# A change to a kernel

A Trainium2 kernel in Tile for eight cores. Each change is traced through the code before it is run; then its result is given, and at the end why.

## The inputs

From the reference program:

~~~python
D_MODEL = 1024
BATCH = 1
SEQ = 512
DEPTH = 1
PLE_DIM = 256
GLA_HEADS = 4
GLA_DK = D_MODEL // 8
GLA_DV = D_MODEL // 4
GLA_GATE_RANK = 16
GLA_GATE_TAU = 16.0
GLA_CHUNK = 64
MOBA_HEADS = 8
MOBA_DH = D_MODEL // 8
MOBA_BLOCK = 256
MOBA_TOPK = 3
MOBA_QCHUNK = 32
D_FF = 4 * D_MODEL
EPS = 1e-6
IN_SPLITS = (
    GLA_HEADS * GLA_DK,
    GLA_HEADS * GLA_DK,
    GLA_HEADS * GLA_DV,
    GLA_GATE_RANK,
    GLA_HEADS * GLA_DV,
    MOBA_HEADS * MOBA_DH,
    MOBA_HEADS * MOBA_DH,
    MOBA_HEADS * MOBA_DH,
    D_MODEL,
    D_MODEL,
)
N_IN = sum(IN_SPLITS)
kernel_name = 'hybrid_gla_moba_gated_block'
_drawn_inputs = setup_float32
def setup_float32(seed: int = 0) -> dict:
    key = jax.random.key(0)
    ks = jax.random.split(key, 20)
    def nrm(k, shape, fan_in, scale=1.0):
        return jax.random.normal(k, shape, jnp.float32) * (scale * fan_in ** -0.5)
    def gain(k, shape):
        return 1.0 + 0.05 * jax.random.normal(k, shape, jnp.float32)
    return {
        'x': jax.random.normal(ks[0], (BATCH, SEQ, D_MODEL), jnp.float32),
        'p': jax.random.normal(ks[1], (DEPTH, BATCH, SEQ, PLE_DIM), jnp.float32),
        'norm_mix': gain(ks[2], (DEPTH, D_MODEL)),
        'w_in': nrm(ks[3], (DEPTH, D_MODEL, N_IN), D_MODEL),
        'gla_gate_w2': nrm(ks[4], (DEPTH, GLA_GATE_RANK, GLA_HEADS * GLA_DK), GLA_GATE_RANK),
        'gla_gate_b': 0.1 * jax.random.normal(ks[5], (DEPTH, GLA_HEADS * GLA_DK), jnp.float32),
        'gla_out_norm': gain(ks[6], (DEPTH, GLA_HEADS, GLA_DV)),
        'moba_q_norm': gain(ks[7], (DEPTH, MOBA_DH)),
        'moba_k_norm': gain(ks[8], (DEPTH, MOBA_DH)),
        'w_branch_a': nrm(ks[9], (DEPTH, GLA_HEADS * GLA_DV, D_MODEL), GLA_HEADS * GLA_DV),
        'w_branch_b': nrm(ks[10], (DEPTH, MOBA_HEADS * MOBA_DH, D_MODEL), MOBA_HEADS * MOBA_DH),
        'w_out': nrm(ks[11], (DEPTH, D_MODEL, D_MODEL), D_MODEL, 0.5),
        'norm_mlp': gain(ks[12], (DEPTH, D_MODEL)),
        'w_up': nrm(ks[13], (DEPTH, D_MODEL, D_FF), D_MODEL),
        'w_down': nrm(ks[14], (DEPTH, D_FF, D_MODEL), D_FF, 0.5),
        'norm_ple': gain(ks[15], (DEPTH, D_MODEL)),
        'w_ple_gate': nrm(ks[16], (DEPTH, D_MODEL, D_MODEL), D_MODEL),
        'w_ple': nrm(ks[17], (DEPTH, PLE_DIM, D_MODEL), PLE_DIM, 0.5),
    }
def setup_float32(seed=0):
    import zlib
    import numpy as np
    out = dict(_drawn_inputs(seed))
    spreads = {}
    factors = {'norm_mix': 3.034,
     'gla_gate_w2': 3.316,
     'gla_gate_b': 7.771,
     'gla_out_norm': 6.732,
     'moba_q_norm': 8.0,
     'moba_k_norm': 8.0,
     'norm_ple': 200.0,
     'norm_mlp': 7.497,
     'p': 5.672,
     'w_ple_gate': 8.0,
     'w_ple': 5.676}
    for name, (base, spread) in spreads.items():
        noise = np.random.default_rng([zlib.crc32(name.encode()), seed]).standard_normal(out[name].shape)
        drawn = base * np.exp(spread * noise) if base else spread * noise
        out[name] = __import__('jax').numpy.asarray(drawn.astype(out[name].dtype))
    for name, factor in factors.items():
        out[name] = (out[name] * factor).astype(out[name].dtype)
    return out
def setup_inputs():
    return {k: jnp.asarray(v).astype(jnp.bfloat16) for k, v in setup_float32(0).items()}
~~~

## The kernel

This version passes the check below.

~~~python
from contextlib import ExitStack
import numpy as np
from concourse import mybir
import concourse.bass as bass
from concourse.libnrt import get_dma_mask_from_physical, logical_to_physical_core_id
BF = mybir.dt.bfloat16
FH = mybir.dt.float16
F32 = mybir.dt.float32
AF = mybir.ActivationFunctionType
ALU = mybir.AluOpType
C8 = ("core_a", "core_b", "hbm")
EPS = 1e-6
PLE_SCALE = 2.0 ** -5
UP = ((0,), (1,), (2, 3), (4, 5), (6, 7))
OUT = ((0, 128), (128, 192), (320, 192))
DOWN = ((0, 1), (2, 3), (4, 5), (6,), (7,))
def input_shard_spec():
    return {
        "p": (None, None, C8, None),
        "gla_gate_w2": (None, None, ("core_a", "core_b")),
        "gla_gate_b": (None, ("core_a", "core_b")),
        "gla_out_norm": (None, ("core_a", "core_b"), None),
        "w_branch_a": (None, None, C8),
        "w_branch_b": (None, None, C8),
        "w_up": (None, None, C8),
        "w_down": (None, C8, None),
    }
def kernel(tc, ins, outs):
    nc = tc.nc
    V, S, G, T = nc.vector, nc.scalar, nc.gpsimd, nc.tensor
    out = outs[0]
    pid = nc.partition_id()
    def nosync(later, earlier, why):
        tc.add_manual_dep(later.ins if hasattr(later, "ins") else later, (earlier.ins if hasattr(earlier, "ins") else earlier).name,
                          mybir.DependencyInfo(mybir.DependencyClass.NoSync, mybir.DependencyReason.DATA), reason=why)
    def after(later, earlier, why):
        tc.add_manual_dep(later.ins if hasattr(later, "ins") else later, (earlier.ins if hasattr(earlier, "ins") else earlier).name,
                          mybir.DependencyInfo(mybir.DependencyClass.Sync, mybir.DependencyReason.DATA), reason=why)
    with tc.sbuf_pool(name="sb", bufs=1) as pool, tc.psum_pool(name="ps", bufs=1) as pp:
        shared = dict(x1="wgk", base="wmq", sc="junk", rl="sq", xoT="wgr",
                      x1l="wga", aT="hT0", sd0="xt0", sd1="xt1", sd2="xt2", sd3="xt3", x2b="kn", x2g="qn", sq1="sqo", oe="rqk", ya="rqk", yb="rqk")
        nbufs = dict(PT=4, junk=2, rqk=2, gx=2, sq=2, P=4)
        def sb(shape, dt, name, bufs=1):
            tag = shared.get(name, name)
            return pool.tile(shape, dt, name=name, tag=tag, bufs=nbufs.get(tag, bufs))
        def bank(shape=None, dt=F32):
            return pp.tile(shape or [128, 512], dt, name="bank", tag="bank", bufs=8)
        S.preload_act_table_set("natural_log_exp_and_others")
        ident = sb([128, 128], BF, "ident")
        G.memset(ident[:], 1.0)
        G.affine_select(out=ident[:], in_=ident[:], compare_op=ALU.is_equal, fill=0.0, base=0, pattern=[[-1, 128]], channel_multiplier=1)
        ones = sb([128, 128], BF, "ones")
        V.memset(ones[:], 1.0)
        x = ins["x"][0]
        vecm = sb([8, 128], BF, "vecm")
        xt = [sb([128, 1024], BF, f"xt{t}") for t in range(4)]
        for t in range(3):
            nc.sync.dma_start(out=xt[t][:], in_=x[t * 128:(t + 1) * 128, :])
            if t == 0:
                nc.sync.dma_start(out=vecm[:], in_=ins["norm_mix"].rearrange("o (k p) -> (o k) p", p=128))
        w_in = ins["w_in"][0].rearrange("(k p) c -> p k c", p=128)
        hq = pid // 2
        wlr = sb([128, 8, 16], BF, "wlr")
        def wblk(name, off, by, n=128):
            t = sb([128, 8, n], BF, name)
            nc.sync.dma_start(out=t[:], in_=w_in[:, :, bass.ds(by * n + off, n)])
            return t
        per_core = np.stack([2.0 ** (-np.arange(1, 9, dtype=np.float64)), np.arange(8) % 2], axis=1)
        slope_t = nc.inline_tensor(np.repeat(per_core[:, None, :], 128, axis=1).astype(np.float32), name="slopes_c")
        slope = sb([128, 2], F32, "slope")
        wmk = wblk("wmk", 4112, pid)
        nc.sync.dma_start(out=xt[3][:], in_=x[384:512, :])
        nc.sync.dma_start(out=wlr[:], in_=w_in[:, :, 2048:2064])
        wmq = wblk("wmq", 3088, pid)
        nc.sync.dma_start(out=slope[:], in_=slope_t[bass.ds(pid, 1), :, :].rearrange("o p c -> p (o c)"))
        wgk = wblk("wgk", 512, hq)
        wgq = wblk("wgq", 0, hq)
        wgv = wblk("wgv", 1024, hq, 256)
        wgr = wblk("wgr", 2064, hq, 256)
        wmv = wblk("wmv", 5136, pid)
        wga = wblk("wga", 6160, pid)
        wgb = wblk("wgb", 7184, pid)
        chain = []
        def paced(t, src):
            d = nc.sync.dma_start(out=t, in_=src)
            if len(chain) >= 3:
                after(d, chain[-3], "pace")
            if chain:
                nosync(d, chain[-1], "order")
            chain.append(d)
            return d
        wb = sb([128, 8, 128], BF, "wb")
        paced(wb[:], ins["w_branch_b"][0].rearrange("(k p) c -> p k c", p=128))
        wa = sb([128, 4, 256], BF, "wa")
        paced(wa[:], ins["w_branch_a"][0].rearrange("(h p i) c -> p h (i c)", p=128, i=2))
        vecl = sb([16, 128], BF, "vecl")
        for i, nme in enumerate(("norm_mlp", "norm_ple")):
            nc.sync.dma_start(out=vecl[i * 8:i * 8 + 8, :], in_=ins[nme].rearrange("o (k p) -> (o k) p", p=128))
        po = sb([64, 256], BF, "po")
        nc.sync.dma_start(out=po[:], in_=ins["p"][0, 0])
        xo = sb([64, 1024], BF, "xo")
        nc.sync.dma_start(out=xo[:], in_=x[bass.ds(pid * 64, 64), :])
        def wfull(name, key, kt, cols, split):
            t = sb([128, kt, cols], BF, name)
            src = ins[key][0].rearrange("(k p) c -> p k c", p=128)
            n = kt // split
            ds = [paced(t[:, i * n:(i + 1) * n, :], src[:, i * n:(i + 1) * n, :]) for i in range(split)]
            return t, ds
        wo = sb([128, 8, 1024], BF, "wo")
        wo_src = ins["w_out"][0].rearrange("(k p) c -> p k c", p=128)
        def load_wo(k0, k1, gate=None, n=1, cols=slice(0, 1024)):
            for k in range(k0, k1, n):
                d = paced(wo[:, k:k + n, cols], wo_src[:, k:k + n, cols])
                if gate is not None and k == k0:
                    after(d, gate, "exchange first")
        load_wo(0, 1)
        vec = sb([128, 3], BF, "vec")
        rows = [("gla_gate_b", 0, 1), ("moba_q_norm", 1, 1), ("moba_k_norm", 2, 1)]
        w2 = sb([16, 128], BF, "w2")
        G.dma_start(out=w2[:], in_=ins["gla_gate_w2"][0])
        vgo = sb([128, 2], BF, "vgo")
        G.dma_start(out=vgo[:], in_=ins["gla_out_norm"][0].rearrange("o (p i) -> p (o i)", i=2))
        for nme, r0, n in rows:
            src = ins[nme]
            src = src[:, :] if len(src.shape) == 2 else src[0]
            G.dma_start(out=vec[:, r0:r0 + n], in_=src.rearrange("o (k p) -> p (o k)", p=128))
        def const(v, name):
            t = sb([128, 1], F32, name)
            V.memset(t[:], v)
            return t
        c_one = const(1.0, "c_one")
        c_mhalf = const(-0.5, "c_mhalf")
        smask = sb([128, 4, 64], F32, "smask")
        G.memset(smask[:], 1.0)
        G.memset(smask[:, :, 0:1], 0.0)
        gmask = sb([128, 128], BF, "gmask")
        G.memset(gmask[:], 1.0)
        G.affine_select(out=gmask[:], in_=gmask[:], compare_op=ALU.is_ge, fill=0.0, base=0, pattern=[[1, 128]], channel_multiplier=-1)
        G.affine_select(out=gmask[:, 64:128], in_=gmask[:, 64:128], compare_op=ALU.is_ge, fill=0.0, base=-64, pattern=[[0, 64]], channel_multiplier=1)
        rs = sb([128, 256], BF, "rs")
        ra = [sb([128, 8, 256], FH, f"ra{i}") for i in range(2)]
        rb = [sb([128, 8, 256], FH, f"rb{i}") for i in range(2)]
        ry = sb([128, 8, 64], FH, "ry")
        rh = [sb([128, 8, len(ms_), 64], FH, f"rh{i}") for i, ms_ in enumerate(UP)]
        rd = [sb([128, 8, len(ms_), 64], BF, f"rd{i}") for i, ms_ in enumerate(DOWN)]
        rf = [sb([64 if q == 0 else 128, 1024], BF, f"rf{q}") for q in range(4)]
        recv = [rs] + ra + rb + [ry] + rh + rd + rf
        with tc.collective(replica_groups=[list(range(8))], shared_outs=[t[:] for t in recv], sems=len(recv)) as cc, ExitStack() as ctx:
            sem = {id(t): s for t, s in zip(recv, cc.sems)}
            def exchange(dst, src, kind):
                nd = len(dst.shape)
                fl = {3: lambda a: a[:], 4: lambda a: a[:].rearrange("p r a t -> p r (a t)")}
                d = fl[nd](dst)
                s = sem[id(dst)]
                if kind == "a2a":
                    cc.remote_dma_broadcast_einops(d, fl[len(src.shape)](src), remote_sem=s, rearrange="R p S f -> S p R f")
                else:
                    cc.remote_dma_broadcast_einops(d, src, remote_sem=s, repeat="R p f -> S p R f")
                cc.wait_inc(s, 16, acquire=[dst[:]])
            def peer(arm, rank):
                phys = logical_to_physical_core_id(arm.logical - arm.logical % 8 + rank, arm.node_id_4, trn_type="TRN2")
                assert phys // 8 == arm.pa.phys // 8
                return dict(pid=phys % 8, routing_id=arm.pa.rid, dma_engine_mask=get_dma_mask_from_physical(arm.pa.phys, phys))
            eng = {mybir.EngineType.PE, mybir.EngineType.Activation, mybir.EngineType.DVE, mybir.EngineType.Pool}
            ctx.enter_context(tc.manual_schedule(engines=eng))
            pwarm = bank([128, 128])
            def warm(n):
                for i in range(n):
                    T.matmul(pwarm[:], ones[:], ones[:], start=True, stop=True)
            warm(21)
            identh = sb([128, 128], FH, "identh")
            V.tensor_copy(identh[:], ident[:])
            ss = [sb([128, 1], F32, f"ss{t}") for t in range(4)]
            hT = [sb([128, 4, 512], FH, f"hT{i}") for i in range(2)]
            gmix = sb([128, 8], F32, "gmix")
            junk = [sb([128, 1024], BF, "junk", 2) for t in range(4)]
            def ss_act(t):
                S.activation(junk[t][:], xt[t][:], AF.Square, accum_out=ss[t][:])
            def ss_vec(t, e):
                e.scalar_tensor_tensor(out=junk[t][:], in0=xt[t][:], scalar=1.0, in1=xt[t][:], op0=ALU.mult, op1=ALU.mult, accum_out=ss[t][:])
            pvm = bank([128, 8], BF)
            T.transpose(pvm[:], vecm[:], ident[0:8, 0:8])
            V.tensor_copy(gmix[:], pvm[:])
            ss_act(0)
            ss_act(1)
            def xtrans(t, evict):
                pt = [bank([128, 4, 128], BF) for i in range(2)]
                for k in range(8):
                    T.transpose(pt[k // 4][:, k % 4, :], xt[t][:, k * 128:(k + 1) * 128], ident[:])
                tsl = slice(t * 128, (t + 1) * 128)
                for i in range(2):
                    if evict[i] is V:
                        V.tensor_tensor(out=hT[i][:, :, tsl], in0=pt[i][:], in1=gmix[:, i * 4:i * 4 + 4].unsqueeze(2).to_broadcast([128, 4, 128]), op=ALU.mult)
                    else:
                        for k in range(4):
                            S.activation(hT[i][:, k, tsl], pt[i][:, k, :], AF.Identity, scale=gmix[:, i * 4 + k:i * 4 + k + 1])
            def hk(k):
                return hT[k // 4][:, k % 4, :]
            pmk = bank()
            def mkproj(t, k0, k1):
                for k in range(k0, k1):
                    T.matmul(pmk[:, t * 128:(t + 1) * 128], wmk[:, k, :], hk(k)[:, t * 128:(t + 1) * 128], start=(t == 0 and k == 0), stop=(k == 7), skip_group_check=True)
            ssh = sb([128, 2], F32, "ssh")
            xtrans(0, (V, V))
            xtrans(1, (V, S))
            xtrans(2, (V, S))
            warm(14)
            ss_vec(2, V)
            mkproj(0, 0, 8)
            mkproj(1, 0, 8)
            mkproj(2, 0, 4)
            S.activation(junk[3][:, 512:1024], xt[3][:, 512:1024], AF.Square, accum_out=ssh[:, 1:2])
            V.scalar_tensor_tensor(out=junk[3][:, 0:512], in0=xt[3][:, 0:512], scalar=1.0, in1=xt[3][:, 0:512], op0=ALU.mult, op1=ALU.mult, accum_out=ssh[:, 0:1])
            xtrans(3, (V, S))
            mkproj(2, 4, 8)
            plr = bank([128, 4, 16])
            def lrproj(t):
                for k in range(8):
                    T.matmul(plr[:, t, :], hk(k)[:, t * 128:(t + 1) * 128], wlr[:, k, :], start=(t == 0 and k == 0), stop=(k == 7), skip_group_check=True)
            for t in range(3):
                lrproj(t)
            V.tensor_add(ss[3][:], ssh[:, 0:1], ssh[:, 1:2])
            mkproj(3, 0, 8)
            lrproj(3)
            lnms = sb([128, 4], F32, "lnms")
            r1 = sb([128, 4], F32, "r1")
            r2 = sb([128, 4], F32, "r2")
            ms = sb([128, 4], F32, "ms")
            for t in range(4):
                V.tensor_scalar(out=ms[:, t:t + 1], in0=ss[t][:], scalar1=1.0 / 1024, scalar2=EPS, op0=ALU.mult, op1=ALU.add)
            S.activation(lnms[:], ms[:], AF.Ln)
            S.activation(r1[:], lnms[:], AF.Exp, scale=-0.5)
            S.activation(r2[:], lnms[:], AF.Exp, scale=-1.0)
            De = sb([128, 4, 128], BF, "De")
            Dr = sb([128, 4, 128], FH, "Dr")
            for t in range(4):
                G.tensor_scalar(out=De[:, t, :], in0=ident[:], scalar1=ms[:, t:t + 1], scalar2=128 * EPS, op0=ALU.mult, op1=ALU.mult)
            for t in range(4):
                lastd = G.tensor_scalar(out=Dr[:, t, :], in0=identh[:], scalar1=r1[:, t:t + 1], scalar2=1.0, op0=ALU.mult, op1=ALU.mult)
            zt = pid % 2
            def ho(k, t=None):
                return hT[k // 4][:, k % 4, bass.ds(zt * 256, 256) if t is None else bass.ds(zt * 256 + t * 128, 128)]
            def own(a, n):
                return a[:, bass.ds(zt * n, n)]
            def proj(w, tile=None, fill=None):
                tile = tile if tile is not None else bank()
                for k in range(8):
                    T.matmul(tile[:], w[:, k, :], hk(k), start=(k == 0), stop=(k == 7))
                    if fill and k in fill:
                        fill[k]()
                return tile
            bias = sb([128, 512], F32, "bias")
            nosync(G.iota(bias[:], pattern=[[1, 512]], base=-384, channel_multiplier=-1, allow_small_or_imprecise_dtypes=True), lastd, "diagonals first")
            G.tensor_scalar(out=bias[:], in0=bias[:], scalar1=slope[:, 0:1], scalar2=-1.0, op0=ALU.mult, op1=ALU.mult)
            G.affine_select(out=bias[:], in_=bias[:], compare_op=ALU.is_ge, fill=1e30, base=384, pattern=[[-1, 512]], channel_multiplier=1)
            def sumsq(sq):
                p = bank()
                T.matmul(p[:], ones[:], sq[:], start=True, stop=True)
                return p
            gl = sb([128, 2, 16], FH, "gl")
            glrT = sb([16, 256], FH, "glrT")
            vc = sb([128, 5], F32, "vc")
            rk = sb([128, 512], F32, "rqk", 2)
            rq = sb([128, 512], F32, "rqk", 2)
            kn = sb([128, 512], FH, "kn")
            qn = sb([128, 512], FH, "qn")
            az = sb([128, 256], F32, "az")
            mz = sb([128, 256], F32, "mz")
            cz = sb([128, 256], F32, "cz")
            nqg = sb([128, 1], F32, "nqg")
            ngb = sb([128, 1], F32, "ngb")
            sqk = sb([128, 512], BF, "sq", 2)
            sqq = sb([128, 512], BF, "sq", 2)
            V.tensor_tensor(out=gl[:], in0=plr[:, bass.ds(zt * 2, 2), :], in1=own(r1, 2).unsqueeze(2).to_broadcast([128, 2, 16]), op=ALU.mult)
            def f_glrT():
                pglr = bank([16, 256], FH)
                for t in range(2):
                    T.transpose(pglr[:, t * 128:(t + 1) * 128], gl[:, t, :], identh[:])
                V.tensor_copy(glrT[:], pglr[:])
                V.tensor_copy(vc[:, 0:3], vec[:])
                V.tensor_scalar(out=nqg[:], in0=vc[:, 1:2], scalar1=-1.0, scalar2=None, op0=ALU.mult)
                V.tensor_copy(vc[:, 3:5], vgo[:])
                V.tensor_scalar(out=ngb[:], in0=vc[:, 0:1], scalar1=-1.0, scalar2=None, op0=ALU.mult)
                V.tensor_add(sqk[:], sqk[:], De[:].rearrange("p t c -> p (t c)"))
            def f_z():
                pz = bank([128, 256])
                T.matmul(pz[:], w2[:], glrT[:], start=True, stop=True)
                V.tensor_scalar(out=mz[:], in0=pz[:], scalar1=vc[:, 0:1], scalar2=0.0, op0=ALU.add, op1=ALU.min)
                V.scalar_tensor_tensor(out=az[:], in0=mz[:], scalar=2.0, in1=pz[:], op0=ALU.mult, op1=ALU.subtract)
            def f_ssk():
                p = sumsq(sqk)
                S.activation(az[:], az[:], AF.Exp, bias=ngb[:])
                S.activation(rk[:], p[:], AF.Ln, scale=1.0 / 128)
                S.activation(az[:], az[:], AF.Ln, bias=c_one[:])
            S.activation(sqk[:], pmk[:], AF.Square)
            pmq = proj(wmq, fill={1: f_glrT, 3: f_z, 4: f_ssk})
            V.tensor_sub(mz[:], mz[:], az[:])
            V.tensor_tensor_scan(out=cz[:], data0=smask[:].rearrange("p a b -> p (a b)"), data1=mz[:], initial=0.0, op0=ALU.mult, op1=ALU.add)
            S.activation(sqq[:], pmq[:], AF.Square)
            S.activation(rk[:], rk[:], AF.Exp, scale=-0.5)
            V.tensor_add(sqq[:], sqq[:], De[:].rearrange("p t c -> p (t c)"))
            eb = sb([128, 256], F32, "eb")
            enb = sb([128, 256], F32, "enb")
            dec = sb([128, 4], F32, "dec")
            dcum = sb([128, 4], F32, "dcum")
            V.memset(dcum[:, 0:1], 1.0)
            kdT = sb([128, 256], BF, "kdT")
            qdT = sb([128, 256], BF, "qdT")
            qd2 = sb([128, 4, 64], BF, "qd2")
            qc = sb([128, 4, 64], BF, "qc")
            def proj_own(w):
                tile = bank([128, 256])
                for k in range(8):
                    T.matmul(tile[:], w[:, k, :], ho(k), start=(k == 0), stop=(k == 7))
                return tile
            pk = proj_own(wgk)
            pq = bank([128, 256])
            for k in range(8):
                T.matmul(pq[:], wgq[:, k, :], ho(k), start=(k == 0), stop=(k == 7))
            vt0 = sb([128, 2, 256], FH, "vt0")
            vt1 = sb([128, 4, 128], FH, "vt1")
            def mproj(pt, t):
                for k in range(8):
                    T.matmul(pt[:, t, :], hk(k)[:, t * 128:(t + 1) * 128], wmv[:, k, :], start=(t == 0 and k == 0), stop=(k == 7), skip_group_check=True)
            P = [sb([128, 512], BF, "P", 4) for i in range(4)]
            rsum = [sb([128, 1], F32, "rsum", 4) for i in range(4)]
            dgp = [sb([128, 128], BF, "dgp", 4) for i in range(4)]
            nmx = [sb([128, 1], F32, "nmx", 4) for i in range(4)]
            sc = [sb([128, 512], F32, "sc", 2) for i in range(4)]
            PT = [sb([128, 512], BF, "PT", 4) for i in range(4)]
            R = [sb([128, 256], BF, f"R{n}") for n in range(4)]
            AT = sb([128, 2, 128], BF, "AT")
            sS = sb([128, 256], BF, "sS")
            rB = sb([128, 512], F32, "rB")
            kd = sb([128, 2, 128], BF, "kd")
            def scores(i):
                w = (i + 1) * 128
                psc = bank()
                T.matmul(psc[:, 0:w], qn[:, i * 128:(i + 1) * 128], kn[:, 0:w], start=True, stop=True)
                return psc
            def softmax(i, psc):
                w = (i + 1) * 128
                V.tensor_tensor_reduce(out=sc[i][:, 0:w], in0=psc[:, 0:w], in1=bias[:, 384 - i * 128:512], scale=1.0, scalar=3e38, op0=ALU.add, op1=ALU.min, accum_out=nmx[i][:])
                S.activation(P[i][:, 0:w], sc[i][:, 0:w], AF.Exp, bias=nmx[i][:], scale=-1.0, accum_out=rsum[i][:])
            def inv(i):
                V.reciprocal(rsum[i][:], rsum[i][:])
                G.tensor_scalar(out=dgp[i][:], in0=ident[:], scalar1=rsum[i][:], scalar2=1.0, op0=ALU.mult, op1=ALU.mult)
            def f_rB():
                prb = bank()
                for t in range(4):
                    T.matmul(prb[:, t * 128:(t + 1) * 128], ones[:], Dr[:, t, :], start=True, stop=True)
                S.copy(rB[:], prb[:])
            def f_PT(i):
                ppt = bank()
                for j in range(i + 1):
                    T.matmul(ppt[:, j * 128:(j + 1) * 128], P[i][:, j * 128:(j + 1) * 128], dgp[i][:], start=True, stop=True)
                w = (i + 1) * 128
                S.copy(PT[i][:, 0:w], ppt[:, 0:w])
            def f_kdT():
                pkt = bank([128, 256], BF)
                for t in range(2):
                    T.transpose(pkt[:, t * 128:(t + 1) * 128], kdT[:, t * 128:(t + 1) * 128], ident[:])
                S.copy(kd[:], pkt[:].rearrange("p (t c) -> p t c", t=2))
            def f_A():
                pA = bank([128, 256])
                for t in range(2):
                    o = slice(t * 128, (t + 1) * 128)
                    T.matmul(pA[:, o], kdT[:, o], qdT[:, o], start=True, stop=True)
                return pA
            pgv = [bank([128, 256]) for t in range(2)]
            r2o = sb([128, 2], F32, "r2o")
            V.tensor_copy(r2o[:], own(r2, 2))
            def gproj(t, k0, k1):
                for k in range(k0, k1):
                    T.matmul(pgv[t][:], ho(k, t), wgv[:, k, :], start=(k == 0), stop=(k == 7))
            gproj(0, 0, 4)
            pssq = sumsq(sqq)
            S.activation(enb[:], cz[:], AF.Exp, scale=-1.0 / 16)
            S.activation(eb[:], cz[:], AF.Exp, scale=1.0 / 16)
            S.activation(dec[:], cz[:].rearrange("p (n c) -> p n c", c=64)[:, :, 63], AF.Exp, scale=1.0 / 16)
            S.activation(rq[:], pssq[:], AF.Ln)
            S.activation(rq[:], rq[:], AF.Exp, scale=-0.5)
            V.tensor_mul(kdT[:], pk[:], enb[:])
            V.scalar_tensor_tensor(out=qdT[:], in0=pq[:], scalar=128.0 ** -0.5, in1=eb[:], op0=ALU.mult, op1=ALU.mult)
            V.scalar_tensor_tensor(out=kn[:], in0=pmk[:], scalar=vc[:, 2:3], in1=rk[:], op0=ALU.mult, op1=ALU.mult)
            V.scalar_tensor_tensor(out=qn[:], in0=pmq[:], scalar=nqg[:], in1=rq[:], op0=ALU.mult, op1=ALU.mult)
            V.tensor_tensor_scan(out=dcum[:, 1:4], data0=dec[:, 0:3], data1=smask[:, 0:3, 0], initial=1.0, op0=ALU.mult, op1=ALU.add)
            qdc = qdT[:].rearrange("p (n c) -> p n c", c=64)
            G.tensor_tensor(out=qd2[:, 1:4, :], in0=qdc[:, 1:4, :], in1=dec[:, 0:3].unsqueeze(2).to_broadcast([128, 3, 64]), op=ALU.mult)
            G.tensor_tensor(out=qc[:], in0=qdc, in1=dcum[:].unsqueeze(2).to_broadcast([128, 4, 64]), op=ALU.mult)
            gproj(0, 4, 8)
            f_kdT()
            S.activation(vt0[:, 0, :], pgv[0][:], AF.Copy, scale=r2o[:, 0:1])
            gproj(1, 0, 8)
            S.activation(vt0[:, 1, :], pgv[1][:], AF.Copy, scale=r2o[:, 1:2])
            pgr = bank([128, 2, 256])
            def grproj(i, k0, k1):
                for k in range(k0, k1):
                    T.matmul(pgr[:, i, :], wgr[:, k, :].rearrange("p (c i) -> p i c", i=2)[:, i, :], ho(k), start=(i == 0 and k == 0), stop=(k == 7), skip_group_check=True)
            grproj(0, 0, 4)
            pkv = [bank(), bank()]
            for n in range(4):
                t, o = n // 2, (n % 2) * 64
                T.matmul(pkv[n % 2][:, t * 256:(t + 1) * 256], kd[o:o + 64, t, :], vt0[o:o + 64, t, :], start=True, stop=True)
            psc = [scores(i) for i in range(3)]
            S.copy(R[0][:], pkv[0][:, 0:256])
            softmax(0, psc[0])
            softmax(1, psc[1])
            f_rB()
            for n in range(1, 4):
                t = n // 2
                V.scalar_tensor_tensor(out=R[n][:], in0=R[n - 1][:], scalar=dec[:, n - 1:n], in1=pkv[n % 2][:, t * 256:(t + 1) * 256], op0=ALU.mult, op1=ALU.add)
            lasts = V.tensor_scalar(out=sS[:], in0=R[3][:], scalar1=dec[:, 3:4], scalar2=None, op0=ALU.mult)
            for arm in tc.SwitchCoreId([mybir.EngineType.Pool]):
                to = peer(arm, arm.logical % 8 ^ 1)
                assert to["dma_engine_mask"] == 0xFFFF
                cc.remote_dma(rs[:], sS[:], remote_sem=sem[id(rs)], **to)
            cc.wait_inc(sem[id(rs)], 16, acquire=[rs[:]])
            load_wo(1, 5, lasts, 2)
            softmax(2, psc[2])
            inv(0)
            inv(1)
            psc3 = scores(3)
            grproj(0, 4, 8)
            grproj(1, 0, 4)
            pA = f_A()
            grproj(1, 4, 8)
            softmax(3, psc3)
            V.tensor_tensor(out=AT[:], in0=pA[:].rearrange("p (t c) -> p t c", t=2), in1=gmask[:].unsqueeze(1).to_broadcast([128, 2, 128]), op=ALU.mult)
            inv(2)
            gx = sb([128, 2, 256], F32, "gx", 2)
            V.tensor_tensor(out=gx[:], in0=pgr[:], in1=own(rB, 256).unsqueeze(1).to_broadcast([128, 2, 256]), op=ALU.mult)
            inv(3)
            pmv = bank([128, 4, 128])
            mproj(pmv, 0)
            mproj(pmv, 1)
            oe = sb([128, 2, 256], F32, "oe")
            S.activation(oe[:], gx[:], AF.Exp, scale=-1.0)
            mproj(pmv, 2)
            f_PT(0)
            f_PT(1)
            mproj(pmv, 3)
            V.tensor_tensor(out=vt1[:], in0=pmv[:], in1=r1[:].unsqueeze(2).to_broadcast([128, 4, 128]), op=ALU.mult)
            f_PT(2)
            Sin = sb([128, 256], BF, "Sin")
            V.tensor_scalar(out=Sin[:], in0=rs[:], scalar1=slope[:, 1:2], scalar2=None, op0=ALU.mult)
            silu = sb([128, 2, 256], F32, "silu")
            pga = bank()
            sbb = [sb([128, 256], FH, f"sbb{i}") for i in range(2)]
            def gaproj(k0, k1):
                for k in range(k0, k1):
                    T.matmul(pga[:], wga[:, k, :], hk(k), start=(k == 0), stop=(k == 7))
            lastb = []
            def silu_in(i):
                V.scalar_tensor_tensor(out=silu[:, i, :], in0=po_a[:, i, :], scalar=vc[:, 3 + i:4 + i], in1=silu[:, i, :], op0=ALU.mult, op1=ALU.mult)
            def pv(h):
                po_b = bank([128, 256])
                for i in (2 * h, 2 * h + 1):
                    o = slice((i % 2) * 128, (i % 2 + 1) * 128)
                    for j in range(i + 1):
                        T.matmul(po_b[:, o], vt1[:, j, :], PT[i][:, j * 128:(j + 1) * 128], start=(j == 0), stop=(j == i))
                lastb.append(V.tensor_copy(sbb[h][:], po_b[:]))
                exchange(rb[h], sbb[h][:], "ag")
            gaproj(0, 2)
            f_PT(3)
            pv(0)
            po_a = bank([128, 2, 256])
            for i in range(2):
                for t in range(2):
                    T.matmul(po_a[:, i, t * 128:(t + 1) * 128], vt0[:, t, :].rearrange("p (c i) -> p i c", i=2)[:, i, :], AT[:, t, :], start=(i == 0 and t == 0), stop=False, skip_group_check=True)
                for n in range(1, 4):
                    T.matmul(po_a[:, i, n * 64:(n + 1) * 64], R[n - 1][:].rearrange("p (c i) -> p i c", i=2)[:, i, :], qd2[:, n, :], start=False, stop=False, skip_group_check=True)
            for i in range(2):
                T.matmul(po_a[:, i, :], Sin[:].rearrange("p (c i) -> p i c", i=2)[:, i, :], qc[:].rearrange("p n c -> p (n c)"), start=False, stop=True, skip_group_check=True)
            S.activation(oe[:], oe[:], AF.Ln, bias=c_one[:])
            sqo = sb([128, 2, 256], BF, "sqo")
            S.activation(sqo[:], po_a[:], AF.Square)
            S.activation(oe[:], oe[:], AF.Exp, scale=-1.0)
            pv(1)
            load_wo(5, 6, lastb[1])
            gaproj(2, 6)
            V.scalar_tensor_tensor(out=sqo[:, 0, :], in0=own(De, 2).rearrange("p t c -> p (t c)"), scalar=2.0, in1=sqo[:, 0, :], op0=ALU.mult, op1=ALU.add)
            V.tensor_mul(silu[:], oe[:], gx[:])
            for i in range(2):
                silu_in(i)
            pso = bank([128, 256])
            for i in (1, 0):
                T.matmul(pso[:], ones[:], sqo[:, i, :], start=(i == 1), stop=(i == 0))
            r4 = sb([128, 256], F32, "r4")
            S.activation(r4[:], pso[:], AF.Ln, scale=1.0 / 256)
            S.activation(r4[:], r4[:], AF.Exp, scale=-0.5)
            S.preload_act_table_set("exp_and_others")
            gaproj(6, 8)
            sa = [sb([128, 256], FH, f"sa{i}") for i in range(2)]
            for i in range(2):
                lasta = V.tensor_mul(sa[i][:], silu[:, i, :], r4[:])
                exchange(ra[i], sa[i][:], "ag")
            wpl, wpl_dma = wfull("wpl", "w_ple", 2, 1024, 1)
            after(wpl_dma[0], lasta, "exchange first")
            load_wo(6, 7)
            load_wo(7, 8, cols=slice(0, 512))
            wu = sb([128, 8, 512], BF, "wu")
            wu_src = ins["w_up"][0].rearrange("(k p) c -> p k c", p=128)
            def load_wu(q, gate=None):
                d = paced(wu[:, 2 * q:2 * q + 2, :], wu_src[:, 2 * q:2 * q + 2, :])
                if gate is not None:
                    after(d, gate, "exchange first")
            ga = sb([128, 512], F32, "gx", 2)
            V.tensor_mul(ga[:], pga[:], rB[:])
            pgb = proj(wgb)
            tga = sb([128, 512], FH, "tga")
            S.activation(tga[:], ga[:], AF.Tanh, scale=0.5)
            gb = sb([128, 512], F32, "gx", 2)
            V.tensor_mul(gb[:], pgb[:], rB[:])
            tgb = sb([128, 512], FH, "tgb")
            S.activation(tgb[:], gb[:], AF.Tanh, scale=0.5)
            ident2 = sb([128, 128], BF, "ident2")
            V.tensor_scalar(out=ident2[:], in0=ident[:], scalar1=2.0, scalar2=None, op0=ALU.mult)
            pyb = bank()
            for i in range(2):
                for r in range(8):
                    T.matmul(pyb[:, i * 256:(i + 1) * 256], wb[:, r, :], rb[i][:, r, :], start=(i == 0 and r == 0), stop=(r == 7), skip_group_check=True)
            yb = sb([128, 512], FH, "yb")
            V.scalar_tensor_tensor(out=yb[:], in0=tgb[:], scalar=1.0, in1=pyb[:], op0=ALU.add, op1=ALU.mult)
            ya = sb([128, 512], FH, "ya")
            sy = sb([128, 8, 64], FH, "sy")
            pieces = ((0, 192, ((0, 0, 192),)), (192, 192, ((0, 192, 256), (1, 0, 128))), (384, 128, ((1, 128, 256),)))
            pya = [bank([128, n]) for _, n, _ in pieces]
            for i in range(2):
                for pt, (t0, n, parts) in zip(pya, pieces):
                    for q, (z, a, b) in enumerate(parts):
                        o = z * 256 + a - t0
                        for h in range(4):
                            T.matmul(pt[:, o:o + b - a], wa[:, h, i * 128:(i + 1) * 128], ra[i][:, 2 * h + z, a:b], start=(i == 0 and h == 0 and q == 0), stop=(i == 1 and h == 3), skip_group_check=True)
            def y_add(e, q):
                t0, n, _ = pieces[q]
                return e.tensor_tensor(out=sy[:, t0 // 64:(t0 + n) // 64, :].rearrange("p r t -> p (r t)"), in0=ya[:, t0:t0 + n], in1=yb[:, t0:t0 + n], op=ALU.add)
            for q, (pt, (t0, n, _)) in enumerate(zip(pya, pieces)):
                yq = V.scalar_tensor_tensor(out=ya[:, t0:t0 + n], in0=tga[:, t0:t0 + n], scalar=1.0, in1=pt[:], op0=ALU.add, op1=ALU.mult)
                if q == 1:
                    mid = yq
            y_add(G, 0)
            y_add(V, 1)
            y_add(V, 2)
            exchange(ry, sy, "a2a")
            load_wo(7, 8, mid, cols=slice(512, 1024))
            load_wu(0)
            pvl = bank([128, 16], BF)
            T.transpose(pvl[:], vecl[:], ident[0:16, 0:16])
            vl = sb([128, 16], F32, "vl")
            V.tensor_copy(vl[:], pvl[:])
            V.tensor_scalar(out=vl[:, 0:8], in0=vl[:, 0:8], scalar1=0.5, scalar2=None, op0=ALU.mult)
            V.tensor_scalar(out=vl[:, 8:16], in0=vl[:, 8:16], scalar1=PLE_SCALE, scalar2=None, op0=ALU.mult)
            ppo = bank([128, 128], BF)
            for k in range(2):
                T.transpose(ppo[:, k * 64:(k + 1) * 64], po[:, k * 128:(k + 1) * 128], ident[0:64, 0:64])
            poT = sb([128, 2, 64], BF, "poT")
            V.tensor_scalar(out=poT[:], in0=ppo[:].rearrange("p (k t) -> p k t", k=2), scalar1=0.5, scalar2=None, op0=ALU.mult)
            pw = sb([128, 512], FH, "pw")
            px1 = [bank([128, len(ms_), 64]) for ms_ in UP]
            for q, ms_ in enumerate(UP):
                for j, m in enumerate(ms_):
                    T.matmul(px1[q][:, j, :], xo[:, m * 128:(m + 1) * 128], ident2[0:64, 0:64], start=(j == 0), stop=False, skip_group_check=True)
            warm(6)
            px2 = bank()
            for k in range(2):
                for u in range(2):
                    T.matmul(px2[u * 64:(u + 1) * 64, :], poT[:, k, :], wpl[:, k, u * 512:(u + 1) * 512], start=(k == 0), stop=False, skip_group_check=True)
            S.copy(pw[:], px2[:])
            warm(2)
            x1 = sb([128, 8, 64], F32, "x1")
            x1g = [sb([128, len(ms_), 64], FH, f"x1g{i}") for i, ms_ in enumerate(UP)]
            sq1 = sb([128, 8, 64], BF, "sq1")
            for q in range(len(UP)):
                for k in range(8):
                    for j, m in enumerate(UP[q]):
                        T.matmul(px1[q][:, j, :], wo[:, k, m * 128:(m + 1) * 128], ry[:, k, :], start=False, stop=(k == 7), skip_group_check=True)
                n = len(UP[q])
                hs = slice(UP[q][0], UP[q][0] + n)
                lastx = V.tensor_tensor(out=x1g[q][:], in0=px1[q][:], in1=vl[:, hs].unsqueeze(2).to_broadcast([128, n, 64]), op=ALU.mult)
                exchange(rh[q], x1g[q][:].rearrange("p k t -> p (k t)"), "ag")
                if q == 0:
                    load_wu(1, lastx)
                S.activation(sq1[:, hs, :], px1[q][:], AF.Square, scale=0.5)
                S.mul(x1[:, hs, :], px1[q][:], 0.5)
            load_wu(2, lastx)
            load_wu(3)
            wd, wd_dmas = wfull("wd", "w_down", 4, 1024, 2)
            wpg = sb([128, 8, 1024], BF, "wpg")
            wpg_src = ins["w_ple_gate"][0].rearrange("(k p) c -> p k c", p=128)
            def load_wpg(k0, n, gate=None):
                d = paced(wpg[:, k0:k0 + n, :], wpg_src[:, k0:k0 + n, :])
                if gate is not None:
                    after(d, gate, "exchange first")
            for k in (0, 2, 4):
                load_wpg(k, 2)
            pds = {}
            def resid():
                for c in (3, 4):
                    a, b = DOWN[c][0] - 6, DOWN[c][-1] - 5
                    pds[c] = bank([128, b - a, 64])
                    for part in (x1h, x1l):
                        T.matmul(pds[c][:], ident[:], part[:, a:b, :], start=(part is x1h), stop=False, skip_group_check=True)
            rm = sb([128, 64], F32, "rm")
            x1s = sb([128, 8, 64], F32, "x1s")
            x1h = sb([128, 2, 64], BF, "x1h")
            x1l = sb([128, 2, 64], BF, "x1l")
            eps2 = sb([128, 64], F32, "eps2")
            def norm():
                pn = bank([128, 64])
                for k in range(8):
                    T.matmul(pn[:], ones[:], sq1[:, k, :], start=(k == 0), stop=(k == 7))
                V.tensor_scalar(out=rm[:], in0=pn[:], scalar1=1.0 / 1024, scalar2=EPS, op0=ALU.mult, op1=ALU.add)
                V.tensor_tensor(out=x1s[:], in0=x1[:], in1=rm[:].unsqueeze(1).to_broadcast([128, 8, 64]), op=ALU.mult)
                V.tensor_copy(x1h[:], x1s[:, 6:8, :])
                V.tensor_sub(x1l[:], x1s[:, 6:8, :], x1h[:])
                V.scalar_tensor_tensor(out=eps2[:], in0=rm[:], scalar=1024 * EPS / 128, in1=rm[:], op0=ALU.mult, op1=ALU.mult)
                V.reciprocal(rm[:], rm[:])
            aT = sb([128, 4, 512], BF, "aT")
            pu = [bank() for f in range(4)]
            for q, ms_ in enumerate(UP):
                if q == 2:
                    norm()
                for f in range(4):
                    for j, k in enumerate(ms_):
                        T.matmul(pu[f][:], wu[:, k, f * 128:(f + 1) * 128], rh[q][:, :, j, :], start=(k == 0), stop=(k == 7))
                    if q == len(UP) - 1:
                        rl = sb([128, 512], FH, "rl", 2)
                        S.activation(rl[:], pu[f][:], AF.Relu)
                        V.tensor_mul(aT[:, f, :], rl[:], rl[:])
            x2b = sb([128, 8, 64], FH, "x2b")
            x2g = sb([128, 8, 64], BF, "x2g")
            xr = [sb([128, 2, 64], F32, f"xr{c}") for c in range(3)]
            sq2 = sb([128, 8, 64], BF, "sq2")
            sd = [sb([128, 8, len(ms_), 64], BF, f"sd{i}") for i, ms_ in enumerate(DOWN)]
            def down(c):
                n = len(DOWN[c])
                if c == 4:
                    for a, b in ((0, 4), (4, 6), (6, 8)):
                        pt = bank([128, (b - a) * 64])
                        for f in range(4):
                            T.matmul(pt[:], wd[:, f, 896:1024], aT[:, f, a * 64:b * 64], start=(f == 0), stop=(f == 3))
                        S.copy(sd[c][:, a:b, 0, :], pt[:].rearrange("p (r t) -> p r t", t=64))
                else:
                    pt = [bank() for i in range(n)]
                    steps = [(i, f) for i in range(n) for f in range(4)]
                    if c == 0:
                        steps = [(0, 0), (0, 1), (1, 0), (1, 1), (0, 2), (1, 2), (0, 3), (1, 3)]
                    for j, (i, f) in enumerate(steps):
                        if c == 0 and j == 2:
                            resid()
                        m = DOWN[c][i]
                        T.matmul(pt[i][:], wd[:, f, m * 128:(m + 1) * 128], aT[:, f, :], start=(f == 0), stop=(f == 3))
                    for i in range(n):
                        copied = (V.tensor_copy if (c, i) == (0, 1) else S.copy)(sd[c][:, :, i, :], pt[i][:].rearrange("p (r t) -> p r t", t=64))
                exchange(rd[c], sd[c], "a2a")
                if c < 2:
                    load_wpg(6 + c, 1, copied)
            acc = {}
            def gated(c):
                cs = slice(DOWN[c][0], DOWN[c][-1] + 1)
                G.tensor_tensor(out=x2g[:, cs, :], in0=xr[c][:], in1=vl[:, 8 + cs.start:8 + cs.stop].unsqueeze(2).to_broadcast([128, len(DOWN[c]), 64]), op=ALU.mult)
            def reduce(c):
                n = len(DOWN[c])
                pd = pds[c] if c in pds else bank([128, n, 64])
                pdf = pd[:].rearrange("p m t -> p (m t)")
                for r in range(8):
                    T.matmul(pdf, ident[:], rd[c][:, r, :, :].rearrange("p m t -> p (m t)"), start=(r == 0 and c < 2), stop=(r == 7), skip_group_check=True)
                if c not in pds:
                    V.tensor_add(xr[c][:], pd[:], x1s[:, DOWN[c][0]:DOWN[c][-1] + 1, :])
                    gated(c)
            def sum_v(c):
                V.tensor_reduce(out=xr[c][:].rearrange("p m t -> p (m t)"), in_=rd[c][:].rearrange("p r m t -> p (m t) r"), axis=mybir.AxisListType.X, op=ALU.add)
            def finish_v(c):
                V.tensor_add(xr[c][:], xr[c][:], x1s[:, DOWN[c][0]:DOWN[c][-1] + 1, :])
                gated(c)
            def raw(c):
                return pds[c] if c in pds else xr[c]
            def square(c):
                S.activation(sq2[:, DOWN[c][0]:DOWN[c][-1] + 1, :], raw(c)[:], AF.Square)
            def reduce_g(c):
                for i, k in enumerate(DOWN[c]):
                    V.tensor_scalar(out=x2g[:, k, :], in0=pds[c][:, i, :], scalar1=vl[:, 8 + k:9 + k], scalar2=None, op0=ALU.mult)
            def real(c):
                (G if c < 2 else V).tensor_tensor(out=x2b[:, DOWN[c][0]:DOWN[c][-1] + 1, :], in0=raw(c)[:], in1=rm[:].unsqueeze(1).to_broadcast([128, len(DOWN[c]), 64]), op=ALU.mult)
            def gate(c):
                for k in DOWN[c]:
                    for u in range(2):
                        T.matmul(acc["pss2"][u * 64:(u + 1) * 64, :], sq2[:, k, :], ones[:, 0:1], start=(k == 0), stop=(k == 7), skip_group_check=True)
            def logits(c, ks=None):
                for k in ks or DOWN[c]:
                    for u in range(2):
                        T.matmul(acc["ppg"][u * 64:(u + 1) * 64, :], x2g[:, k, :], wpg[:, k, u * 512:(u + 1) * 512], start=(k == 0), stop=(k == 7), skip_group_check=True)
            def token_major():
                for kk in range(8):
                    u, k = kk // 4, kk % 4
                    T.matmul(px2[u * 64:(u + 1) * 64, k * 128:(k + 1) * 128], x2b[:, kk, :], identh[:], start=False, stop=True, skip_group_check=True)
            down(0)
            down(1)
            sum_v(0)
            acc["ppg"], acc["pss2"] = bank(), bank([128, 1])
            finish_v(0)
            down(2)
            real(0)
            sum_v(1)
            down(3)
            square(0)
            finish_v(1)
            G.tensor_tensor(out=sq2[:, 0, :], in0=sq2[:, 0, :], in1=eps2[:], op=ALU.add)
            down(4)
            square(1)
            def sum_k(i):
                V.tensor_reduce(out=xr[2][:, i, :], in_=rd[2][:, :, i, :].rearrange("p r t -> p t r"), axis=mybir.AxisListType.X, op=ALU.add)
            def finish_k(i, e):
                e.tensor_tensor(out=xr[2][:, i, :], in0=xr[2][:, i, :], in1=x1s[:, 4 + i, :], op=ALU.add)
                G.tensor_tensor(out=x2g[:, 4 + i, :], in0=xr[2][:, i, :], in1=vl[:, 12 + i:13 + i].to_broadcast([128, 64]), op=ALU.mult)
                S.activation(sq2[:, 4 + i, :], xr[2][:, i, :], AF.Square)
            sum_k(0)
            sum_k(1)
            logits(0)
            logits(1)
            gate(0)
            gate(1)
            finish_k(0, G)
            finish_k(1, V)
            reduce(3)
            square(3)
            reduce_g(3)
            real(1)
            reduce(4)
            square(4)
            reduce_g(4)
            logits(2, (4,))
            for c in (2, 3, 4):
                gate(c)
            logits(2, (5,))
            logits(3)
            logits(4)
            ppg, pss2 = acc["ppg"], acc["pss2"]
            rp = sb([128, 1], F32, "rp")
            V.tensor_scalar(out=rp[:], in0=pss2[:], scalar1=(2 * PLE_SCALE) ** 2 / 1024, scalar2=None, op0=ALU.mult)
            for c in range(2, 5):
                real(c)
            token_major()
            G.tensor_tensor(out=rp[:], in0=rp[:], in1=c_mhalf[:], op=ALU.pow)
            fo = sb([128, 512], BF, "fo")
            tg = sb([128, 512], FH, "tg")
            for c0, w in OUT:
                S.activation(tg[:, c0:c0 + w], ppg[:, c0:c0 + w], AF.Tanh, scale=rp[:])
            def f_mul(i):
                c0, w = OUT[i]
                V.tensor_mul(tg[:, c0:c0 + w], tg[:, c0:c0 + w], pw[:, c0:c0 + w])
            def f_add(i):
                c0, w = OUT[i]
                V.tensor_add(fo[:, c0:c0 + w], tg[:, c0:c0 + w], px2[:, c0:c0 + w])
            f_mul(0)
            f_add(0)
            f_mul(1)
            f_mul(2)
            f_add(1)
            f_add(2)
            for arm in tc.SwitchCoreId([mybir.EngineType.Pool]):
                rank = arm.logical % 8
                if rank:
                    to = peer(arm, 0)
                    for i, (c0, w) in enumerate(OUT):
                        for u in range(2):
                            a = rank % 2 * 64 if rank > 1 else 0
                            cc.remote_dma(rf[rank // 2][a:a + 64, u * 512 + c0:u * 512 + c0 + w], fo[u * 64:u * 64 + 64, c0:c0 + w], remote_sem=sem[id(rf[rank // 2])], **to)
                else:
                    chip = [logical_to_physical_core_id(arm.logical + q, arm.node_id_4, trn_type="TRN2") for q in range(8)]
                    n = [get_dma_mask_from_physical(q, chip[0]).bit_count() for q in chip]
                    for q in range(4):
                        cc.wait_inc(sem[id(rf[q])], 2 * len(OUT) * sum(n[max(2 * q, 1):2 * q + 2]), acquire=[rf[q][:]])
            with tc.If(pid == 0):
                nc.sync.dma_start(out=out[0, 0:64, :].rearrange("t (u c) -> u t c", u=2), in_=fo[:])
                nc.sync.dma_start(out=out[0, 64:128, :], in_=rf[0][:])
                for q in (2, 1, 3):
                    nc.sync.dma_start(out=out[0, q * 128:q * 128 + 128, :], in_=rf[q][:])
~~~

## The check

Each version is built for the chip and then run in the instruction-level simulator with its race detector on. The run must end, and the outputs must be finite and agree with the reference within bounds. A version can fail by a data race, a semaphore race, a deadlock, NaN or inf, wrong values, a read of memory that it has not written, or a refusal by the build. The simulator fills memory that was never written with NaN and refuses most reads of bytes that still belong to an earlier tile. Tile gives a tile its slot at its first write; tiles of one tag take their slots in the order in which the code first writes them, while other ready work may be reordered; a deadlock over slots is found when the kernel is built. The race detector takes semaphore waits and drains, with what follows from them, as order. Queue order serves between TensorE's matmuls and transposes, except in the row-tile case below; on another engine it does not order a compute instruction's write after an earlier compute instruction's read, whatever the distance. It also counts as data races, when nothing orders them, two engines on one PSUM bank and 32-partition quadrant, reads included; two matmuls from different row tiles of one tiling mode into one bank and quadrant; and two Pool instructions in which different Q7 cores both read or both write the same 16 partitions, the cores being counted from each operand's start partition. A wait on an engine's compute instruction covers its earlier compute instructions. Most reads of SBUF or PSUM bytes last written under another tensor's name are refused, padding included.

## Change 1, to the kernel above

~~~diff
--- before.py
+++ after.py
@@ -170,19 +170,29 @@
             warm(21)
             identh = sb([128, 128], FH, "identh")
             V.tensor_copy(identh[:], ident[:])
-            ss = [sb([128, 1], F32, f"ss{t}") for t in range(4)]
+            sst = sb([128, 4], F32, "sst")
+            ss = [sst[:, t:t + 1] for t in range(4)]
             hT = [sb([128, 4, 512], FH, f"hT{i}") for i in range(2)]
             gmix = sb([128, 8], F32, "gmix")
             junk = [sb([128, 1024], BF, "junk", 2) for t in range(4)]
             def ss_act(t):
-                S.activation(junk[t][:], xt[t][:], AF.Square, accum_out=ss[t][:])
+                S.activation(junk[t][:], xt[t][:], AF.Square, accum_out=ss[t])
             def ss_vec(t, e):
-                e.scalar_tensor_tensor(out=junk[t][:], in0=xt[t][:], scalar=1.0, in1=xt[t][:], op0=ALU.mult, op1=ALU.mult, accum_out=ss[t][:])
+                e.scalar_tensor_tensor(out=junk[t][:], in0=xt[t][:], scalar=1.0, in1=xt[t][:], op0=ALU.mult, op1=ALU.mult, accum_out=ss[t])
             pvm = bank([128, 8], BF)
             T.transpose(pvm[:], vecm[:], ident[0:8, 0:8])
             V.tensor_copy(gmix[:], pvm[:])
             ss_act(0)
             ss_act(1)
+            def xtrans_last():
+                tsl = slice(384, 512)
+                pt = [bank([128, n, 128], BF) for n in (5, 3)]
+                for k in range(8):
+                    T.transpose(pt[k // 5][:, k % 5, :], xt[3][:, k * 128:(k + 1) * 128], ident[:])
+                V.tensor_tensor(out=hT[0][:, :, tsl], in0=pt[0][:, 0:4, :], in1=gmix[:, 0:4].unsqueeze(2).to_broadcast([128, 4, 128]), op=ALU.mult)
+                V.tensor_scalar(out=hT[1][:, 0, tsl], in0=pt[0][:, 4, :], scalar1=gmix[:, 4:5], scalar2=None, op0=ALU.mult)
+                for k in (1, 2, 3):
+                    S.activation(hT[1][:, k, tsl], pt[1][:, k - 1, :], AF.Identity, scale=gmix[:, 4 + k:5 + k])
             def xtrans(t, evict):
                 pt = [bank([128, 4, 128], BF) for i in range(2)]
                 for k in range(8):
@@ -210,8 +220,8 @@
             mkproj(1, 0, 8)
             mkproj(2, 0, 4)
             S.activation(junk[3][:, 512:1024], xt[3][:, 512:1024], AF.Square, accum_out=ssh[:, 1:2])
-            V.scalar_tensor_tensor(out=junk[3][:, 0:512], in0=xt[3][:, 0:512], scalar=1.0, in1=xt[3][:, 0:512], op0=ALU.mult, op1=ALU.mult, accum_out=ssh[:, 0:1])
-            xtrans(3, (V, S))
+            G.scalar_tensor_tensor(out=junk[3][:, 0:512], in0=xt[3][:, 0:512], scalar=1.0, in1=xt[3][:, 0:512], op0=ALU.mult, op1=ALU.mult, accum_out=ssh[:, 0:1])
+            xtrans_last()
             mkproj(2, 4, 8)
             plr = bank([128, 4, 16])
             def lrproj(t):
@@ -219,15 +229,14 @@
                     T.matmul(plr[:, t, :], hk(k)[:, t * 128:(t + 1) * 128], wlr[:, k, :], start=(t == 0 and k == 0), stop=(k == 7), skip_group_check=True)
             for t in range(3):
                 lrproj(t)
-            V.tensor_add(ss[3][:], ssh[:, 0:1], ssh[:, 1:2])
+            G.tensor_tensor(out=ss[3], in0=ssh[:, 0:1], in1=ssh[:, 1:2], op=ALU.add)
             mkproj(3, 0, 8)
             lrproj(3)
             lnms = sb([128, 4], F32, "lnms")
             r1 = sb([128, 4], F32, "r1")
             r2 = sb([128, 4], F32, "r2")
             ms = sb([128, 4], F32, "ms")
-            for t in range(4):
-                V.tensor_scalar(out=ms[:, t:t + 1], in0=ss[t][:], scalar1=1.0 / 1024, scalar2=EPS, op0=ALU.mult, op1=ALU.add)
+            G.tensor_scalar(out=ms[:], in0=sst[:], scalar1=1.0 / 1024, scalar2=EPS, op0=ALU.mult, op1=ALU.add)
             S.activation(lnms[:], ms[:], AF.Ln)
             S.activation(r1[:], lnms[:], AF.Exp, scale=-0.5)
             S.activation(r2[:], lnms[:], AF.Exp, scale=-1.0)
~~~

### Trace

1. The diff, hunk by hunk.
 - Four `[128, 1]` F32 tiles `ss0`..`ss3` become one `[128, 4]` F32 tile `sst`; `ss[t]` is now the access pattern `sst[:, t:t+1]`.
 - `ss_act` and `ss_vec` pass `accum_out=ss[t]` without `[:]`.
 - `xtrans_last` is new. It uses two bank-tag tiles of `[128, 5, 128]` and `[128, 3, 128]` BF, four blocks evicted by one V multiply, one by a V `tensor_scalar`, three by S.
 - The square of `xt[3][:, 0:512]` into `junk[3]` and `ssh[:, 0:1]` moves from V to G, and `xtrans(3, (V, S))` gives way to `xtrans_last()`.
 - The add into `ss[3]` moves from V to G.
 - Four V `tensor_scalar` instructions into `ms` become one G instruction over `[128, 4]`.

2. `sst`: who writes which column before `G.tensor_scalar(out=ms[:], in0=sst[:], ...)`? `ss_act(0)` and `ss_act(1)` write bytes 0-3 and 4-7 from ScalarE. `ss_vec(2, V)` writes bytes 8-11. `G.tensor_tensor(out=ss[3], ...)` writes bytes 12-15. All 16 bytes are written under the name `sst`, each start is a multiple of 4, and the reader comes after all four in the code. Tile tracks each read after write per tile, so G waits for S and V. If Tile took the columns as overlapping, it would only add S-to-V-to-G waits in program order. No stale `ss[t][:]` reference remains in the printed code: the last two users, the add and the `ms` loop, are both replaced.

3. Does removing tags `ss0`..`ss3` break a sharing entry? The `shared` dictionary names `wgk`, `wmq`, `junk`, `sq`, `hT0`, `xt0` and others, but no `ss` tag. The new tag `sst` has its own slot and the default one buffer. SBUF does not grow.

4. `xtrans_last` banks. For k = 0, `k // 5 = 0` and `k % 5 = 0`: `pt[0][:, 0, :]`, bytes 0-255. For k = 4: `pt[0][:, 4, :]`, bytes 1024-1279. For k = 5: `pt[1][:, 0, :]`; for k = 7: `pt[1][:, 2, :]`, bytes 512-767. Both tiles fit in a 2 KiB bank. Each transpose writes 128 BF elements in a unit-step run of even length on a 4-byte boundary, so each element lands at its own address by the Trainium skill's PSUM page.

5. Does a transpose's clearing of the written bits harm an earlier block in `pt[0]`? Only bits are cleared, the data stay, and nothing accumulates there. The old code put four transposes in a bank in the same way; the fifth lies at fresh columns, so the data of blocks 0-3 survive.

6. Could two engines meet in one bank? `pt[0]` is read by V twice: `in0=pt[0][:, 0:4, :]` and `in0=pt[0][:, 4, :]`. `pt[1]` is read only by S, for k - 1 = 0, 1, 2. Had S taken block 4, it would share a bank with V; the 5/3 split keeps one reader per bank. TensorE writes precede these reads by Tile's dependencies, which the PSUM bank tracker holds at bank level. Closed.

7. Gains and destinations. Block 4 goes to `hT[1][:, 0, 384:512]` with `gmix[:, 4:5]`; before, i = 1 and k = 0 gave the same. S for k = 1 takes block 5 with `gmix[:, 5:6]` into `hT[1][:, 1, tsl]`; k = 3 takes block 7 with `gmix[:, 7:8]`. All eight slices of `hT` for tokens 384-511 are written, with the right gain. V and S write disjoint slices of `hT[1]`, and `mkproj(3, 0, 8)` and `lrproj(3)` come later and wait for both engines.

8. Bank rotation. The old call made two `bank` tiles at this place, first written in order; the new one makes two as well, with `plr` after. The count over 8 slots is unchanged. The release of `pt[0]` now hangs on two V reads, neither of which needs a later bank. No cycle.

9. `junk[3]`: two slots. `junk[0]` and `junk[1]` are written by S, `junk[2]` follows `junk[0]`, and `junk[3]` follows `junk[1]`. `junk[3]` is first written by S on columns 512-1023, then by G on 0-511. Does anything order G against S's write of `junk[1]` in the same bytes? The slot's release depends on all its accessors, and Tile makes the new tile's accessors wait on it; G is subject to that as V was. Later `sc` tiles (`sc="junk"`), written by V, take these slots after the release of `junk[3]`, now including G. That needs only `xt[3]` and the slot, so G does not wait on `sc`.

10. Legality of `G.scalar_tensor_tensor(... accum_out=ssh[:, 0:1])`. Its operands are `xt[3]`, `junk[3]` and `ssh`, all SBUF, with 128 partitions from 0; no PSUM. The output is BF and the accumulator F32. GpSimd has elementwise two-input work, slower than VectorE. Whether the Pool form takes an accumulator output the Trainium skill does not say. The helper `ss_vec(t, e)` takes an engine argument for exactly this form, but every printed call passes V, so it proves nothing. This stays open as the main risk.

11. Order on G. Its new run is square-sum, add, `ms`, then `De` and `Dr`. The add reads `ssh[:, 0:1]` from G and `ssh[:, 1:2]` from S. Each Pool instruction spans partitions 0-127 from start 0, so core k touches 16k..16k+15 in every operand, and no other core's partitions are read. The warning about consecutive Pool instructions concerns reads of another core's partitions, and here there are none; Tile's semaphores cover the read after write besides.

12. Wait cycle? S reaches `S.activation(lnms[:], ms[:], AF.Ln)` and waits for G's `ms`. G's add waits for S's square of `xt[3]`, which stands earlier on S, before the `xtrans_last` evictions. G's `Dr` waits for `r1` from S, and comes after `ms` on G. The chain runs S, G, S, G forward only. V no longer writes `ms`, and `De` on G reads `ms` from G itself. The later `nosync(G.iota, lastd)` still finds `lastd`.

13. Values. `ms = sst / 1024 + EPS` for four columns at once, the same arithmetic. The half sum of squares is formed in F32 from the same BF inputs. Only the order of addition may differ, far below any bound.

14. Weighing. Banks, columns, slots and the wait chain all close. The riskiest new access is the eviction of block 4 beside S's, closed by V alone reading `pt[0]`. The one open point is the Pool accumulator output: if it fails, it fails as a refusal at the build, and no printed line shows such a refusal. The forecast is that the version passes.

Verdict before the run: it passes the check (chance of passing: 72 in 100).

### Result

The version was refused by the build.

~~~text
ValueError: I-319: Engine Pool is invalid for TensorScalarPtr instruction. Must be DVE. A scalar_tensor_tensor runs only on the Vector engine (DVE), and the compiler refuses the program. Use nc.vector.scalar_tensor_tensor
~~~

## Trying a fix

Step 10 left this open: the refused `scalar_tensor_tensor` on Pool is the change's `G.scalar_tensor_tensor` into `junk[3]` and `ssh[:, 0:1]`, and I-319 demands DVE whatever the accumulator. That line must return to V; the other moves to G can stay, and `ss_vec` is only called with V.

~~~diff
--- before.py
+++ after.py
@@ -221,5 +221,5 @@
             mkproj(2, 0, 4)
             S.activation(junk[3][:, 512:1024], xt[3][:, 512:1024], AF.Square, accum_out=ssh[:, 1:2])
-            G.scalar_tensor_tensor(out=junk[3][:, 0:512], in0=xt[3][:, 0:512], scalar=1.0, in1=xt[3][:, 0:512], op0=ALU.mult, op1=ALU.mult, accum_out=ssh[:, 0:1])
+            V.scalar_tensor_tensor(out=junk[3][:, 0:512], in0=xt[3][:, 0:512], scalar=1.0, in1=xt[3][:, 0:512], op0=ALU.mult, op1=ALU.mult, accum_out=ssh[:, 0:1])
             xtrans_last()
             mkproj(2, 4, 8)
~~~

The only Pool `scalar_tensor_tensor` is gone, and the square is the line that passed before. G now adds halves written by V and S, then forms `ms`; both use instruction forms already common on G, in SBUF from partition 0. V needs nothing from G between the square and its evictions, so no cycle arises. Slots and banks are unchanged by the repair. The remaining risk is a fault in `sst` or in the 5/3 split that the refusal hid, which looks small. Chance of passing: 92 in 100.

The patched version passed the check.

The run confirms that the one operation on Pool was the fault, and that `sst`, the 5/3 split and the add and `ms` on G pass beside the restored V line; the patched version was not run on a chip. The patch cures the fault for the check. It gives up the move of the first half's square from V to G and adds no other order. The hunks it keeps passed together, and no run tested one of them alone.

## Why change 1 failed

The rule that decides comes from the message: the build ties `scalar_tensor_tensor` to the Vector engine, so the pair of operation and engine is refused. Buffers, shapes and waits play no part. Before the change every executed `scalar_tensor_tensor` stood on V, and G had only operations that the build accepts there.

On a chip. The build refuses this version, so no program exists and nothing reaches a chip.

The trace in hindsight. Step 10 stood at the right line and left it open. It asked whether "the Pool form takes an accumulator output", and so assumed that a Pool form of `scalar_tensor_tensor` exists. Step 14 carried the same narrowed question forward and then forecast a pass.

The printed code held a strong hint. Every other executed `scalar_tensor_tensor` stands on V, while the G calls are `memset`, `affine_select`, `iota`, `tensor_scalar`, `tensor_tensor` and `dma_start`. The helper's argument `e` is only ever V, as the step itself saw. The hint is not proof, because no printed line states the rule, but a new pair of operation and engine deserved more weight than the banks and slots.

The conclusions on banks and columns agree with the patched version, which keeps those lines and passes. There the square is back on V, so G's add waits for V and S, and the wait chain still closes.

To carry over. When a change moves an instruction from `nc.vector` to `nc.gpsimd`, check that this exact operation is allowed on Pool before checking its operands: `scalar_tensor_tensor` is refused there, while the plain `tensor_tensor` and `tensor_scalar` of this kernel are accepted.
